# A change to a kernel

A Trainium2 kernel in raw Bass. Each change is traced through the code before it is run; then its result is given, and at the end why.

## The inputs

From the reference program:

~~~python
D_MODEL = 1024
BATCH = 1
SEQ = 256
DEPTH = 1
HEAD_DIM = 64
N_HEADS_A = D_MODEL // (2 * HEAD_DIM)
N_HEADS_B = D_MODEL // (2 * HEAD_DIM)
WIDTH_A = N_HEADS_A * HEAD_DIM
WIDTH_B = N_HEADS_B * HEAD_DIM
MIX_WIDTH = WIDTH_A + WIDTH_B
N_IDX_HEADS = 8
IDX_DIM = 64
TOPK_MAX = 256
D_FF = 2816
N_BUCKETS = 32
MAX_DISTANCE = 128
SPARSE_BLOCK = 32
SB_BLOCK = 128
N_SUBLAYERS = 3
N_MOD = 3 * N_SUBLAYERS
EPS = 1e-6
IN_SIZES = [WIDTH_A, WIDTH_A, WIDTH_A, N_IDX_HEADS * IDX_DIM, IDX_DIM, N_IDX_HEADS,
            WIDTH_B, WIDTH_B, WIDTH_B]
IN_COLS = sum(IN_SIZES)
IN_SPLITS = list(np.cumsum(IN_SIZES)[:-1])
DEPTH_2 = 2
N_A = DEPTH_2 // 2
N_B = DEPTH_2 - N_A
DIFF_HEADS = 8
DIFF_HEAD_DIM = 64
DIFF_V_DIM = 2 * DIFF_HEAD_DIM
DIFF_QK_WIDTH = DIFF_HEADS * 2 * DIFF_HEAD_DIM
DIFF_V_WIDTH = DIFF_HEADS * DIFF_V_DIM
MLA_HEADS = 8
MLA_NOPE = 128
MLA_ROPE = 64
MLA_V = 128
Q_LORA = 384
KV_LORA = 256
D_FF_2 = 4 * D_MODEL
ROPE_THETA = 10000.0
SUBLN_EPS = 1e-5
def setup_inputs(seed=0):
    out = dict(first_inputs(seed))
    for name, value in second_inputs(seed + 1).items():
        if name != "x":
            out[name + "_2"] = value
    return out
def setup_inputs(seed=0):
    import zlib
    import numpy as np
    out = dict(_drawn_inputs(seed))
    spreads = {}
    factors = {'g_out_b': 3.159,
     'attn_norm_g_2': 3.169,
     'lambda_q2_2': 8.0,
     'lambda_k2_2': 6.884,
     'subln_g_2': 4.569,
     'kv_in_norm_g_2': 8.0,
     'kv_norm_g_2': 8.0,
     'q_norm_g_2': 8.0,
     'mlp_norm_g_2': 2.743,
     'final_norm_g_2': 7.879,
     'lambda_q1_2': 6.194,
     'lambda_k1_2': 3.055}
    for name, (base, spread) in spreads.items():
        noise = np.random.default_rng([zlib.crc32(name.encode()), seed]).standard_normal(out[name].shape)
        drawn = base * np.exp(spread * noise) if base else spread * noise
        out[name] = __import__('jax').numpy.asarray(drawn.astype(out[name].dtype))
    for name, factor in factors.items():
        out[name] = (out[name] * factor).astype(out[name].dtype)
    return out
~~~

## The kernel

This version passes the check below. Parts that the changes do not touch are left out, as marked.

~~~python
from contextlib import ExitStack
import numpy as np
import concourse.bass as bass
from concourse import mybir
P = 128
D = 1024
T = 256
UW = 1024
CW = 2 * UW
NR = 5
NS = 5
NEG = -float(2 ** 100)
MASKED, TAKEN, BETWEEN = -1.0e38, -3.0e38, -2.0e38
EPS = 1e-6
DFF = 2816
# ... lines 16 to 39 left out
NEARLY = 256
LAST = 3
# ... lines 42 to 50 left out
def stream_plan():
    def spread(units, mods, wide=1.15):
        out, rest = [], [("ada", m) for m in mods for _ in range(8)]
# ... lines 54 to 68 left out
    rest = ffn("ffn0_", DFF // P, ("gate", "up"), 8)
# ... lines 70 to 86 left out
class Lane:
    def __init__(self, engine, sem):
        self.engine, self.sem = engine, sem
# ... lines 90 to 96 left out
    def do(self, op, *after):
        self.wait(*after)
        self.count += 1
        op(self.engine).then_inc(self.sem, 1)
        return self.sem, self.count
# ... lines 102 to 108 left out
    def last(self):
# ... lines 110 to 112 left out
        self.ap, self.free = ap, []
# ... lines 114 to 119 left out
        room.free = list(after)
# ... lines 121 to 130 left out
class Side:
    def __init__(self, width, gap=2, cost=0):
        self.width, self.gap, self.cost, self.now = width, gap, cost, 0
        self.waiting, self.active = [], []
    def add(self, part, when=lambda: True):
        self.waiting.append((part, when))
# ... lines 137 to 151 left out
    def nudge(self, time=1):
        self.now += time
        for _ in range(2):
            if self.active and self.active[0][0] <= self.now:
                self.advance(self.active.pop(0)[1])
            elif len(self.active) >= self.width or not self.begin():
                return
    def step(self, begin=True):
        self.now += 1
        if (begin or not self.active) and len(self.active) < self.width and self.begin():
            return
        at, part = self.active.pop(0)
        self.now = max(self.now, at)
        self.advance(part)
def build(nc, stream, x, c_row, cols, const, g_post, rel, lam, final_g, out):
    plan = stream_plan()
    with ExitStack() as ctx:
# ... lines 169 to 176 left out
        tmp = sb("tmp", [P, 2, D])
# ... lines 178 to 194 left out
        dg = sb("dg", [P, 2, P])
# ... lines 196 to 203 left out
        pacc = ctx.enter_context(nc.psum_tensor("pacc", [P, 4, 512], F32))
        scratch = nc.dram_tensor("bias_rows", [8, 384], F32).ap()
        pe = Lane(nc.tensor, sem("s_pe"))
        act = Lane(nc.scalar, sem("s_act"))
        dve = Lane(nc.vector, sem("s_dve"))
# ... lines 209 to 212 left out
        fix = [Room(pacc[:, b, :]) for b in range(4)]
        def open_fix(first=False):
            banks.items[:] = fix + banks.items if first else banks.items + fix
        def close_fix():
            for b in fix:
# ... lines 218 to 228 left out
        ident, ones = const_of("ident"), const_of("ones")
        pos = {"chunk": 0, "unit": 0, "used": 0, "split": 0}
        freed, ready, raw_free = {}, {}, {}
        hold = []
# ... lines 233 to 243 left out
        t_const = act.load(cst[:, 0:NEARLY], const[:, 0:NEARLY], s_k, 16)
# ... lines 245 to 249 left out
        def ada_unit(m, src, arrived):
            k = ada["n"][m]
            ada["n"][m] += 1
            t = dve.do(lambda e: e.scalar_tensor_tensor(src, src, 1.0, silu_c[:, :], ALU.mult, ALU.mult,
# ... lines 254 to 256 left out
        def feed(until=None, limit=100):
            while not hold and limit and pos["unit"] < (until or len(plan)):
                limit -= 1
                n, w = pos["unit"], pos["split"]
                kind = plan[n][0]
                c = n // 2
                arrived = (s_raw[c % NR], 16 * (c // NR + 1))
                src = raw[:, c % NR, (n % 2) * UW:(n % 2 + 1) * UW]
                if kind == "ada":
                    raw_free[n] = ada_unit(plan[n][1], src, arrived)
                elif kind == "pad":
                    raw_free[n] = []
                else:
                    if w >= NS and w - NS not in freed:
                        return
                    s, room = w % NS, freed.get(w - NS, [])
                    t_hi = act.do(lambda e: e.activation(whi[:, s, :], src, ACT.Copy), arrived, room)
                    t_lo = dve.do(lambda e: e.tensor_tensor(wlo[:, s, :], src, whi[:, s, :].bitcast(F32),
                                                            ALU.subtract), arrived, room, t_hi)
                    ready[w] = raw_free[n] = [t_hi, t_lo]
                    pos["split"] += 1
# ... lines 278 to 283 stand in the diff
                n = pos["used"]
                assert weights[n] == name, (weights[n], name)
                pos["used"] += 1
                self.n, self.ready, s = n, ready[n], n % NS
                self.hi, self.lo = whi[:, s, :], wlo[:, s, :]
            def part(self, a, b):
                return self.hi[:, a:b], self.lo[:, a:b]
            def release(self, tok):
                freed[self.n] = [tok]
        def products(outs, after, signal=True, between=None):
            tok = None
            for n, (o, pairs, start, stop) in enumerate(outs):
                for k, (lt, rh, late) in enumerate(pairs):
                    pe.wait(after, late)
                    for j, (a, b) in enumerate(((0, 0), (0, 1), (1, 0))):
                        first, last = k == 0 and j == 0, k == len(pairs) - 1 and j == 2
                        def op(e):
                            return e.matmul(o, lt[a], rh[b], start=start and first, stop=stop and last)
                        if last and n == len(outs) - 1 and signal:
                            tok = pe.do(op)
                        else:
                            pe.quiet(op)
                    if between is not None and k % 4 == 3 and k < len(pairs) - 1:
                        between()
            return tok
# ... lines 309 to 312 left out
        def busy(n):
            b = banks.take()
            for k in range(n):
                tk = put_last(b.ap[:, 0:P], identr[:, :], identr[:, :], True, b.free)
            banks.give(b, tk)
        class Parts:
            def __init__(self, hi, lo, at={}):
                self.hi, self.lo, self.t, self.at, self.half = hi, lo, {}, at, {}
            def rows(self, k):
                if k in self.at:
                    return self.at[k]
# ... lines 324 to 326 left out
        def block_T(o, unit, tiles, parts, after, between=None):
            pairs = [(unit.part(t * P, (t + 1) * P), parts.rows(k), parts.t[k]) for k, t in enumerate(tiles)]
            return products([(o, pairs, True, True)], [*unit.ready, *after], True, between)
        def last_units(names, meeting, cross, between=None):
            units, meets, done = [], [], [[None, None], [None, None]]
            order = [(n, 0, f) for n in range(LAST) for f in range(2)] + [(n, 1, f) for f in range(2) for n in range(LAST)]
            if not cross.halves:
                order = [(0, 0, 0), (0, 0, 1), (1, 0, 0), (1, 0, 1), (0, 1, 0), (2, 0, 0), (2, 0, 1), (1, 1, 0), (2, 1, 0),
                         (0, 1, 1), (1, 1, 1), (2, 1, 1)]
            for n, i, f in order:
# ... lines 337 to 342 left out
                done[i][f] = products([(fix[2 * i + f].ap, [(meet[i], units[n].part(f * 512, f * 512 + 512), late)],
                                        False, n == LAST - 1)], units[n].ready)
                if (i, f) == (1, 1):
                    units[n].release(done[1][1])
                if n == LAST - 1 and not cross.halves:
# ... lines 348 to 351 left out
        def rows_times(names, chunks, parts, beside=None, cross=None, between=None, lead=None):
            def pair(k):
                while k not in parts.t:
                    side.step()
                return [parts.tokens(k, i) for i in range(2)], parts.t[k]
            done, start = [[None, None], [None, None]], 0
            def unit_half(n, u, i, meet, late):
                after = list(u.ready)
                if n == 0:
                    after += fix[2 * i].free + fix[2 * i + 1].free
                for f in range(2):
                    done[i][f] = products([(fix[2 * i + f].ap, [(meet, u.part(f * 512, (f + 1) * 512), late)],
                                            n == 0, n == len(names) - 1)], after)
            if lead is not None:
                units, start = [], 4
                for i in range(2):
                    for n in range(start):
                        if i == 0:
                            units.append(Unit(names[n]))
                        k = chunks[n]
                        unit_half(n, units[n], i, parts.tokens(k, i), parts.half[k, i])
                        if i:
                            units[n].release(done[1][1])
                            feed()
                        elif n == 1:
                            lead()
                if beside:
                    beside()
            for n in range(start, len(names)):
                if cross is not None and n == len(names) - LAST:
                    hold.append(n)
                    return last_units(names[n:], lambda m: pair(chunks[n + m]), cross, between)
                meet, late = pair(chunks[n])
                u = Unit(names[n])
                for i in range(2):
                    unit_half(n, u, i, meet[i], late)
                    if between is not None:
                        between()
                u.release(done[1][1])
                if beside:
                    beside()
                feed()
            return done
# ... lines 395 to 397 left out
        def square_rows(i):
            t_sq.append(act.do(lambda e: e.activation(tmp[:, i, :], h[:, i, :], ACT.Square, accum_out=ssq[:, i:i + 1]),
# ... lines 400 to 413 left out
        t_idr = act.do(lambda e: e.activation(identr[:, :], ident, ACT.Copy), t_const)
        pe.wait(t_const, t_idr)
# ... lines 416 to 426 left out
        def rstd(ssq, n, eps, *after):
            w = ssq.shape[-1]
            v, r = new_stat(w), new_stat(w)
            if isinstance(eps, float):
                t = dve.do(lambda e: e.tensor_scalar(v, ssq, 1.0 / n, eps, ALU.mult, ALU.add), *after)
            else:
                t = dve.do(lambda e: e.scalar_tensor_tensor(v, ssq, 1.0 / n, eps, ALU.mult, ALU.add), *after)
            return r, power(r, v, t)
        def normed(src, dst, n, eps, *after):
            ssq = new_stat()
            t = act.do(lambda e: e.activation(dst, src, ACT.Square, accum_out=ssq), *after)
            r, t = rstd(ssq, n, eps, t)
            return dve.do(lambda e: e.tensor_scalar(dst, src, r, None, ALU.mult), t)
        dg_free = {0: [], 1: []}
        def diagonal(i, r, *after):
            return dve.do(lambda e: e.tensor_scalar(dg[:, i, :], ident, r, None, ALU.mult), *after, dg_free[i])
        def turn(src, chunks, after, by=None):
            held = [banks.take() for _ in range(chunks)]
            tok = {}
            for i in range(2):
                for c in range(chunks):
                    o, a = held[c].ap[:, i * P:(i + 1) * P], src[:, i, c * P:(c + 1) * P]
                    t = after[i][c * P // 512 if len(after[i]) > 1 else 0]
                    if by:
                        tok[c] = pe.do(lambda e: e.matmul(o, a, dg[:, i, :], start=True, stop=True), t, held[c].free)
                    else:
                        tok[c] = pe.do(lambda e: e.transpose(o, a, ident), t, held[c].free)
                if by:
                    dg_free[i] = [tok[chunks - 1]]
            return [(held[c], tok[c]) for c in range(chunks)]
        def part_scaled(held, outs, *after):
            last = {}
            for step in range(len(held) + len(outs) - 1):
                for n, (parts, scale) in enumerate(outs):
                    c = step - n
                    if 0 <= c < len(held):
                        b, tk = held[c]
                        chunk_parts(parts, c, b, last.get(c, tk), scale(c), *after, give=n == len(outs) - 1)
                        last[c] = parts.t[c][1]
        def chunk_parts(parts, k, b, tk, s=None, *after, give=True):
            hi, lo, o = parts.hi[:, k, :], parts.lo[:, k, :], b.ap[:, 0:T]
            if s is None:
                t1 = act.do(lambda e: e.activation(hi, o, ACT.Copy), tk, *after)
# ... lines 470 to 529 left out
        class Crossing:
            halves = True
# ... lines 532 to 586 left out
            def scale(self, i):
# ... lines 588 to 603 left out
            def scaled(self, i, *pairs):
                w = slice(i * P, i * P + P)
                for g in pairs:
                    b, tk = self.held[i][g]
                    for n, (parts, scale, shift, after) in enumerate(self.outs):
                        for c in range(2):
# ... lines 610 to 612 left out
                            else:
                                t = act.do(lambda e: e.activation(z[:, k, w], o, ACT.Identity, bias=shift(k),
                                                                  scale=scale(k)), tk, after())
# ... lines 616 to 640 left out
            def second(self, done):
# ... lines 642 to 670 left out
                self.scale(1)
                self.split(0, 3)
                hold.clear()
            def lead(self):
                feed(limit=1)
# ... lines 676 to 678 left out
                feed(limit=1)
                self.split(1, 1, 2, 3)
                feed()
        class Whole(Crossing):
            halves = False
# ... lines 684 to 688 left out
            def finish(self, first=False, limit=100):
                four = [banks.take() for _ in range(4)]
                held = fix[0:2] + four + fix[2:4] if first else four + fix
                tok = {}
                for i, c in ([(0, c) for c in range(7)] + [(1, c) for c in range(4)] + [(0, 7)] +
                             [(1, c) for c in range(4, 8)]):
                    tok[c, i] = pe.do(lambda e: e.transpose(held[c].ap[:, i * P:(i + 1) * P], h[:, i, c * P:(c + 1) * P],
                                                            ident), self.rows[i][c // 4], held[c].free)
                part_scaled([(b, tok[c, 1]) for c, b in enumerate(held)],
                            [(parts, scale) for parts, scale, _, _ in self.outs])
                hold.clear()
                close_fix()
                feed(None, limit)
        class Ending(Crossing):
            def final(self, i, f):
                w = slice(f * 512, f * 512 + 512)
                self.gated[i, f] = dve.do(lambda e: e.tensor_tensor(tmp[:, i, w], h[:, i, w], fg[:, w], ALU.mult),
# ... lines 706 to 713 left out
            def write(self, i):
                r, t = self.r[i]
                a, b = tmp[:, i, 0:512], tmp[:, i, 512:1024]
                t0 = act.do(lambda e: e.activation(a, a, ACT.Copy, scale=r), t, self.gated[i, 0])
                t1 = dve.do(lambda e: e.tensor_scalar(b, b, r, None, ALU.mult), t, self.gated[i, 1])
# ... lines 719 to 731 left out
        def hidden_steps(j, gate, up, held, tk):
# ... lines 733 to 739 left out
            t = dve.do(lambda e: e.tensor_tensor(hm[:, m, :], sg[:, m, :], up, ALU.mult), t, hid[m])
            for b in held:
                if b in fix:
# ... lines 743 to 746 left out
            t1 = act.do(lambda e: e.activation(hi, hm[:, m, :], ACT.Copy), t, free)
# ... lines 748 to 754 left out
        def first_two(names, parts, lag):
            held, units = [banks.take(), banks.take()], [Unit(n) for n in names]
            toks = [None, None]
            for step in range(8 + lag):
                for n, (b, u) in enumerate(zip(held, units)):
# ... lines 760 to 762 left out
                    toks[n] = products([(b.ap[:, 0:T], [(u.part(k * P, (k + 1) * P), parts.rows(k), parts.t[k])],
                                         k == 0, k == 7)], [*u.ready, *b.free], k == 7)
# ... lines 765 to 767 left out
        def rows_first(name, parts, lead):
            rows = arena[:, 10752:11776].rearrange("p (i w) -> p i w", i=2)
            done, ts = rows_times([(name + "r", k) for k in range(8)], range(8), parts, lead=lead), []
            for i in range(2):
                gate, up = fix[2 * i], fix[2 * i + 1]
                t = act.do(lambda e: e.activation(rows[:, i, :], gate.ap, ACT.Silu), done[i])
                t = dve.do(lambda e: e.tensor_tensor(rows[:, i, :], rows[:, i, :], up.ap, ALU.mult), t, done[i])
                gate.free, up.free = [t], [t]
                ts.append(t)
            def turned():
                now = {}
                for n, (hi, lo) in enumerate(((hhi, hlo), (mhi, mlo))):
                    b = banks.take()
                    for i in range(2):
                        for c in range(2):
                            j = 2 * n + c
                            tk = pe.do(lambda e: e.transpose(b.ap[:, c * T + i * P:c * T + i * P + P],
                                                             rows[:, i, j * P:(j + 1) * P], ident), ts[i], b.free)
                    z = b.ap.rearrange("p (c t) -> p c t", c=2)
                    free = hid["free"].pop(2 * n) + hid["free"].pop(2 * n + 1)
                    t1 = act.do(lambda e: e.activation(hi[:, 0:2, :], z, ACT.Copy), tk, free)
# ... lines 789 to 794 left out
        def feed_forward(name, blocks, gated, parts, cross, extra=None, made=(), ahead=None, turned=None):
# ... lines 796 to 798 left out
            for what, j in steps[:-LAST]:
                if what == "pair" and j == 5 and turned is not None:
                    now.update(turned())
                if what == "down":
# ... lines 803 to 805 left out
                    for i in range(2):
                        outs = [(fix[2 * i + f].ap, [(hidden_tokens(ps, i), u.part(f * 512, f * 512 + 512), pt)],
                                 j == 0, False) for f in range(2)]
                        after = list(u.ready)
                        if j == 0:
                            after += fix[2 * i].free + fix[2 * i + 1].free
                        done.append([products([o], after) for o in outs])
                    u.release(done[1][1])
                    hid["free"][ps] = [done[1][1]]
                    feed()
                elif j == 0:
# ... lines 817 to 823 left out
                    feed()
                elif j not in now:
# ... lines 826 to 832 left out
                    feed()
                    if j == blocks - 1:
                        hold.append(j)
# ... lines 836 to 839 left out
            last = range(blocks - LAST, blocks)
            last_units([(name + "down", n) for n in last],
                       lambda m: ([hidden_tokens(now[last[m]][0], i) for i in range(2)], now[last[m]][1]), cross)
            for n in last:
                hid["free"][now[n][0]] = [pe.last()]
        n1 = Parts(nhi, nlo)
        sc = [mod[:, 0:8], mod[:, 16:24]]
# ... lines 847 to 863 stand in the diff
            t_shift = dve.do(lambda e: e.tensor_tensor(sh[0][:, 0:1], adac[:, 0:1], b_shift[:, 0:1], ALU.add),
                             ada["done"][0, 0], t_cols)
            t_scale = dve.do(lambda e: e.scalar_tensor_tensor(sc[0][:, 0:1], adac[:, 8:9], g_pre[:, 0:1], gain[:, 0:1],
                                                              ALU.mult, ALU.add), ada["done"][1, 0], t_gain)
            return t_shift, t_scale
        def columns(k):
            t_shift = act.do(lambda e: e.activation(sh[0][:, k:k + 1], adac[:, k:k + 1], ACT.Identity,
                                                    bias=col("b_ada", k)), ada["done"][0, k], t_cols)
            t_scale = act.do(lambda e: e.activation(sc[0][:, k:k + 1], adac[:, 8 + k:9 + k], ACT.Identity,
                                                    bias=gain[:, k:k + 1], scale=col("g_pre", k)),
                             ada["done"][1, k], t_gain)
            return t_shift, t_scale
        def rest_of_rows():
            for c in range(1, 8):
                o, tk = zs[c]
                z = wk[:, 0:6, :].rearrange("p a b -> p (a b)")[:, c * T:(c + 1) * T]
                t = act.do(lambda e: e.activation(z, o, ACT.Copy), tk)
                fix[c // 2].free = [t]
                zs[c] = (z, t)
        by_column = [[(j, n) for n in range(2) for j in range(8)]] * 7 + [[(j, n) for j in range(8) for n in range(2)]]
# ... lines 884 to 889 stand in the diff
                feed(3)
# ... lines 891 to 901 stand in the diff
            for four in range(4):
                some = order[4 * four:4 * four + 4]
                passes = [(p, jn) for jn in some for p in ((0, 0), (1, 0), (0, 1))]
                if k == 0:
                    passes = [(p, jn) for p in ((0, 0), (0, 1), (1, 0)) for jn in some]
                left = {jn: 3 for jn in some}
                for (a, c), (j, n) in passes:
                    b, u = held[j], units[n]
                    w, o = u.part(j * P, (j + 1) * P), b.ap[:, n * T:(n + 1) * T]
                    pe.wait([u.ready[a]], [n1.t[k][c]], b.free if k == 0 else [])
                    left[j, n] -= 1
                    first, last = k == 0 and n == 0 and left[j, n] == 2, k == 7 and n == 1 and left[j, n] == 0
                    def op(e):
                        return e.matmul(o, w[a], x[c], start=first, stop=last)
                    done = left[j, n] == 0 and j == [a for a, m in order if m == n][-1]
                    if done or last:
# ... lines 918 to 920 left out
                        if last:
# ... lines 922 to 928 left out
        hold.clear()
        gate_turned[:] = [t_scale]
        feed()
# ... lines 932 to 944 left out
        def modulations(now=False):
            if todo and (todo[0][0], 7) in ada["done"]:
                seen.append(0)
                if now or len(seen) > 2:
                    seen.clear()
                    todo.pop(0)[1]()
                    if not now:
                        feed()
        s_sc, s_tab = sem("s_sc"), sem("s_tab")
        staged, table = arena[:, 6144:8192], arena[:, 10496:12544]
        def constants_and_table():
# ... lines 956 to 963 left out
            for c in range(3):
                s = float(c != 1)
                t_cau = act.do(lambda e: e.activation(causalr[:, c, :], const_of("causal"), ACT.Copy, scale=s), t_late)
                t_str = act.do(lambda e: e.activation(strictr[:, c, :], const_of("strict"), ACT.Copy, scale=s), t_late)
# ... lines 968 to 972 left out
            t = act.do(lambda e: e.activation(wk[0:8, 6, :], b.ap[0:8, 0:384], ACT.Copy), tk)
# ... lines 974 to 980 left out
            for n in range(4):
                b = banks.take()
                tk = put_last(b.ap, const_of("flip"), staged[:, n * 512:(n + 1) * 512], True, t_staged, b.free)
                t = act.do(lambda e: e.activation(table[:, n * 512:(n + 1) * 512], b.ap, ACT.Copy), tk)
# ... lines 985 to 994 left out
        cross = Crossing([(n1, lambda c: sc[1][:, c:c + 1], lambda c: sh[1][:, c:c + 1],
                           lambda: [got["sh1"], got["sc1"]])], 0, lambda: got["g0"], with_ln)
        feed_forward("ffn0_", DFF // P, True, n1, cross, during_ffn0, made, first_gates)
        def view(a, n, rest):
            return arena[:, a:a + n * rest].rearrange("p (n r) -> p n r", n=n)
# ... lines 1000 to 1002 left out
        side = Side(5)
# ... lines 1004 to 1007 left out
        def halved(o, b, s, after, turn=0):
            out = []
            for c in range(2):
                to, of = o[lohi[c], c, :], b[lohi[c], :]
                if (c + turn) % 2:
                    out.append(dve.do(lambda e: e.tensor_scalar(to, of, s, None, ALU.mult), after, t_zero))
                else:
                    out.append(act.do(lambda e: e.activation(to, of, ACT.Copy, scale=s), after, t_zero))
# ... lines 1016 to 1021 left out
        def transpose_p(p, t_p):
            b = banks.take()
            for n in range(3):
                o, a = b.ap[:, n * P:(n + 1) * P], p.ap[:, n * P:(n + 1) * P]
                tk = pe.do(lambda e: e.transpose(o, a, ident), t_p, b.free)
            rooms.give(p, tk)
            pt = rooms.take()
            t = act.do(lambda e: e.activation(pt.ap, b.ap[:, 0:3 * P], ACT.Copy), tk, pt.free)
            banks.give(b, t)
            return pt, t
        def times_v(pt, v, width, *after):
            b = banks.take()
            o = b.ap
            put(o[:, 0:width], pt.ap[:, 0:P], v[0], True, True, *after, b.free)
            put(o[:, width:2 * width], pt.ap[:, P:2 * P], v[0], True, False)
            tk = put_last(o[:, width:2 * width], pt.ap[:, 2 * P:3 * P], v[1])
# ... lines 1038 to 1051 left out
        def scaled_out(b, tk, rs, t_rs, width, at):
            for i in range(2):
                t = dve.do(lambda e: e.tensor_scalar(tmp[:, i, at:at + width], b.ap[:, width * i:width * (i + 1)],
                                                     rs[:, i:i + 1], None, ALU.mult), tk, t_rs)
# ... lines 1056 to 1062 left out
        def index_part():
            t_s = [None, None]
            for hh in range(8):
                while not ripe(8 + hh // 2):
# ... lines 1067 to 1073 left out
                for i in range(2):
# ... lines 1075 to 1077 left out
                    t_s[i] = dve.do(lambda e: e.scalar_tensor_tensor(
                        o, rl.ap[:, a:a + w], wi[:, 8 * i + hh:8 * i + hh + 1], base, ALU.mult, ALU.add),
# ... lines 1080 to 1150 left out
        done = rows_times([("in_v", k) for k in range(8)], range(8), n1, modulations, lead=cross.lead)
# ... lines 1152 to 1164 left out
        for i in range(2):
            b = banks.take()
            pairs = [(n1.tokens(k, i), u.part(k * 72, k * 72 + 72), []) for k in range(8)]
# ... lines 1168 to 1184 left out
        rest = [2]
        def ripe(*js):
            return all(j in t_q and side.now - born[j] >= rest[0] for j in js)
        o1 = Parts(nhi, nlo, {4: (mhi[:, 0, :], mlo[:, 0, :]), 5: (mhi[:, 1, :], mlo[:, 1, :]),
                              6: (mhi[:, 2, :], mlo[:, 2, :]), 7: (hhi[:, 0, :], hlo[:, 0, :])})
        def half_norm(i, a, t_in, junk):
# ... lines 1191 to 1194 left out
            return diagonal(i, r, t)
        def half_norms(a, t_in, free):
            return [half_norm(i, a, t_in, arena[:, free + 512 * i:free + 512 * i + 512]) for i in range(2)]
        def mixed(a, chunk, ts):
            for c in range(4):
                b = banks.take()
                for i in range(2):
                    tk = pe.do(lambda e: e.matmul(b.ap[:, i * P:(i + 1) * P], tmp[:, i, a + c * P:a + (c + 1) * P],
                                                  dg[:, i, :], start=True, stop=True), ts[i], b.free)
                    dg_free[i] = [tk]
                k = chunk + c
                (hi, lo), o, s = o1.rows(k), b.ap[:, 0:T], col("out_g", k)
                t1 = act.do(lambda e: e.activation(hi, o, ACT.Copy, scale=s), tk)
                t2 = dve.do(lambda e: e.scalar_tensor_tensor(lo, o, s, hi.bitcast(F32), ALU.mult, ALU.subtract), t1)
                o1.t[k] = [t1, t2]
                banks.give(b, t2)
        def half_out(a, chunk, t_in, junk):
            ts = half_norms(a, t_in, junk)
            yield 3
            mixed(a, chunk, ts)
            yield
        side.add(index_part(), lambda: ripe(8))
        for hh in range(8):
            side.add(stick_head(hh), lambda hh=hh: ripe(12 + hh // 2, 16 + hh // 2))
        side.add(half_out(512, 4, t_b, 4096), lambda: len(t_b) == 8 and len(t_sel) == 2)
        side.add(half_out(0, 0, t_a, 5120), lambda: len(t_a) == 8 and 7 in o1.t)
        for hh in range(8):
            side.add(sparse_head(hh), lambda hh=hh: ripe(hh // 2, 4 + hh // 2) and sel_at and side.now >= sel_at[0] + 3)
        for n, j in enumerate(IN_ORDER):
            if n == len(IN_ORDER) - 1:
                banks.retire(fix)
            b = banks.take()
            u = Unit(("in_t", j))
            tk = block_T(b.ap[:, 0:T], u, range(8), n1, b.free, side.nudge)
# ... lines 1229 to 1232 left out
            elif g == 1:
                t = [act.do(lambda e: e.activation(kaT[:, m, :], o, ACT.Copy), tk)]
            elif g == 2:
                t = halved(qiT[:, 2 * m:2 * m + 2, :], o, 1.0, tk)
            elif g == 3:
                t = [act.do(lambda e: e.activation(qbT[:, m, :], o, ACT.Copy, scale=0.125), tk)]
# ... lines 1239 to 1243 left out
            feed()
            t_q[j], born[j] = t, side.now
            side.nudge()
            modulations()
        while banks.leaving:
            side.step(False)
# ... lines 1250 to 1253 left out
        cross = Crossing([(n1, lambda c: sc[0][:, c:c + 1], lambda c: sh[0][:, c:c + 1],
                           lambda: [got["sh2"], got["sc2"]])], 1, lambda: got["g1"], with_silu)
        rows_times([("out", k) for k in OUT_ORDER], OUT_ORDER, o1, during_out, cross, side.nudge)
        t_out = [pe.last(), act.last(), dve.last()]
# ... lines 1258 to 1265 left out
        cross = Crossing([(n1, lambda c: col("attn_g", c), None, list)], 0, lambda: got["g2"], with_ln)
        feed_forward("ffn1_", DFF // P, True, n1, cross, modulations, (), other_gates, turned)
        early.close()
        n2 = Parts(sb("n2hi", [P, 8, T], F32R), sb("n2lo", [P, 8, T], F32R))
        g8 = mod[:, 32:33]
        t_g8 = dve.do(lambda e: e.tensor_scalar(g8, col("subln_g"), 1.0 - LAMBDA0, None, ALU.mult))
        cos, sin, rotm = const_of("cos"), const_of("sin"), const_of("rot")
        def diagonals_of(cross):
            return [diagonal(i, *cross.r[i]) for i in range(2)]
        def scaled_tables(ts, at):
            b = banks.take()
            for i, t in enumerate(ts):
                tk = pe.do(lambda e: e.matmul(b.ap[:, i * P:(i + 1) * P], ones, dg[:, i, :], start=True, stop=True), t, b.free)
                dg_free[i] = [tk]
            out = [arena[:, at:at + T], arena[:, at + T:at + 2 * T]]
            for o, a in zip(out, (cos, sin)):
                t = dve.do(lambda e: e.tensor_tensor(o, b.ap[:, 0:T], a, ALU.mult), tk)
            banks.give(b, t)
            return out[0], out[1], t
        def copied_by(a, b, n, factor, *after):
            r, t = factor
            if n % 2:
                return act.do(lambda e: e.activation(a, b, ACT.Copy, scale=r), t, *after)
            return dve.do(lambda e: e.tensor_scalar(a, b, r, None, ALU.mult), t, *after)
        xs = Rooms([Room(sg[:, n, :]) for n in range(2)])
        ys = Rooms([Room(hm[:, n, :]) for n in range(2)])
        def roped(o, b, tk, s, cos=cos, sin=sin, t_tables=None):
            xb, yb = xs.take(), ys.take()
            t = act.do(lambda e: e.activation(xb.ap, b.ap[:, 0:T], ACT.Copy, scale=s), tk, xb.free)
            t0 = pool.do(lambda e: e.tensor_tensor(yb.ap, xb.ap, cos, ALU.mult), t, yb.free, t_tables)
# ... lines 1296 to 1298 left out
            t = dve.do(lambda e: e.tensor_tensor(turned, b.ap[:, T:2 * T], sin, ALU.mult), tk,
                       [] if turned is o else t0, t_tables)
            banks.give(b, t)
            if turned is o:
                t = [dve.do(lambda e: e.tensor_tensor(o, o, yb.ap, ALU.add), t, t0)]
            else:
                t = [dve.do(lambda e: e.tensor_tensor(o[q, c, :], xb.ap[q, :], yb.ap[q, :], ALU.add), t, t0)
# ... lines 1306 to 1318 left out
        done = rows_times([("v", k) for k in range(8)], range(8), n1, during_v, lead=cross.lead)
        l4, lp = lrow.rearrange("p (a d) -> p a d", a=4), arena[:, 10496:10624].rearrange("p (a d) -> p a d", a=2)
        t = dve.do(lambda e: e.tensor_tensor(lp, l4[:, 0:4:2, :], l4[:, 1:4:2, :], ALU.mult), t_l)
        ls, le, nl = new_stat(2), new_stat(2), new_stat(1)
        t = dve.do(lambda e: e.tensor_reduce(ls, lp, AX_X, ALU.add), t)
# ... lines 1324 to 1327 left out
        for i in range(2):
            for f in range(2):
                t = copied_by(vd[:, i, f * 512:f * 512 + 512], fix[2 * i + f].ap, f, cross.r[i], done[i])
                fix[2 * i + f].free = [t]
# ... lines 1332 to 1335 left out
        def diff_head(hh):
            parts, held = [], [banks.take(), banks.take()]
            for b in held:
                masked(b, causalr)
            for c, b in enumerate(held):
                put(b.ap[:, 0:P], qT[:, 2 * hh + c, 0:P], kT[:, hh, 0:P], False, False, t_q[hh], t_q[8 + hh])
                tk = put_last(b.ap[:, P:3 * P], qT[:, 2 * hh + c, P:T], kT[:, hh, :])
                ex = rooms.take()
                sm, t_e = softmax_exp(b.ap, ex, tk)
                banks.give(b, *t_e)
                parts.append((ex, sm, t_e))
            (x0, s0, t0), (x1, s1, t1) = parts
            r0, r1 = new_stat(2), new_stat(2)
            t0 = dve.do(lambda e: e.reciprocal(r0, s0), t0)
            t1 = dve.do(lambda e: e.reciprocal(r1, s1), t1)
            t1 = dve.do(lambda e: e.tensor_scalar(r1, r1, nl, None, ALU.mult), t1, t_nl)
            ts = []
            for i in range(2):
                a, w = widths(i)
                t = dve.do(lambda e: e.tensor_scalar(x0.ap[:, a:a + w], x0.ap[:, a:a + w], r0[:, i:i + 1], None,
                                                     ALU.mult), t0)
                ts.append(dve.do(lambda e: e.scalar_tensor_tensor(x0.ap[:, a:a + w], x1.ap[:, a:a + w], r1[:, i:i + 1],
                                                                  x0.ap[:, a:a + w], ALU.mult, ALU.add), t, t1))
            rooms.give(x1, *ts)
            yield 4
            pt, t = transpose_p(x0, ts)
            yield
            b, tk = times_v(pt, [vd[:, i, P * hh:P * hh + P] for i in range(2)], P, t, t_v)
            ov, ds, ssq = rooms.take(), rooms.take(), new_stat(2)
            for i in range(2):
                to = (ov, ds)[i]
                t = act.do(lambda e: e.activation(to.ap[:, 2 * P:3 * P], b.ap[:, i * P:i * P + P], ACT.Square,
                                                  accum_out=ssq[:, i:i + 1]), tk, to.free)
            r, t = rstd(ssq, P, 1e-5, t)
            for i in range(2):
                t_ov = dve.do(lambda e: e.tensor_scalar(ov.ap[:, i * P:i * P + P], b.ap[:, i * P:i * P + P], r[:, i:i + 1],
                                                        None, ALU.mult), t, ov.free)
            banks.give(b, t_ov)
            rooms.give(ds, t)
            yield 4
            b = banks.take()
            for i in range(2):
                tk = pe.do(lambda e: e.transpose(b.ap[:, i * P:i * P + P], ov.ap[:, i * P:i * P + P], ident), t_ov, b.free)
            rooms.give(ov, tk)
# ... lines 1380 to 1387 stand in the diff
        for hh in range(8):
            for g in (0, 8):
                if hh == 7:
                    banks.retire(fix[2:4] if g else fix[0:2])
                b = banks.take()
                u = Unit(("qk", g + hh))
                tk = block_T(b.ap[:, 0:T], u, range(8), n1, b.free, side.nudge)
                u.release(tk)
                rope = roped(kT[:, hh, :] if g else qT[:, 2 * hh:2 * hh + 2, :], b, tk, 1.0 if g else 0.125, *by_r)
                next(rope)
                feed()
                side.nudge()
                side.soon(rope_end(g + hh, rope))
# ... lines 1401 to 1407 stand in the diff
            def extra():
                steps.append(0)
                if len(steps) == 8:
                    cross.norms(False)
            return extra
        cross, was = Whole([(n1, lambda c: col("kv_in_g", c), None, list),
                            (n2, lambda c: col("attn_g", 8 + c), None, list)], factor=cross), cross
        feed_forward("mlp0_", DFF2 // P, False, n1, cross, norms_later(was))
        cross.finish(True, 2)
        cross.norms()
        t_diag = diagonals_of(cross)
        eps_of = []
        for i in range(2):
            e_, (v, t) = new_stat(), cross.v[i]
# ... lines 1422 to 1443 stand in the diff
            if (name, f) == ("dq", 3):
                ckv, cq = Parts(hhi, hlo), Parts(mhi, mlo)
                part_scaled(turn(tmp[:, :, 0:T], 2, t_ckv), [(ckv, lambda c: col("kv_g", c))])
            feed()
# ... lines 1448 to 1456 stand in the diff
        u.release(tk)
        qn, kn, vm, qr = view(6144, 8, T), view(2048, 8, T), view(4096, 2, D), padded[:, 0:8, :]
# ... lines 1459 to 1465 stand in the diff
            for g in range(2):
                b = banks.take()
                for c in range(2):
                    k = 4 * g + 2 * c
                    tk = block_T(b.ap[:, c * T:(c + 1) * T], u, (k, k + 1), ckv, b.free)
                n = 4 * f + 2 * g
                if n == 0:
                    t_kr = next(rope)
                t = copied(kn[:, n:n + 2, :], b.ap.rearrange("p (c t) -> p c t", c=2), g, tk)
# ... lines 1475 to 1480 stand in the diff
        t_v = []
        for i in range(2):
            for f in range(2):
                t = copied(vm[:, i, f * 512:f * 512 + 512], fix[2 * i + f].ap, f, done[i])
                fix[2 * i + f].free = [t]
                t_v.append(t)
        open_fix()
        scale = 192.0 ** -0.5
        t_qn, t_qr, t_a = {}, {}, []
        t_q = t_qr
        def latent_head(hh):
# ... lines 1492 to 1503 left out
            for i in range(2):
                a, w = widths(i)
                t = dve.do(lambda e: e.tensor_scalar(ex.ap[:, a:a + w], ex.ap[:, a:a + w], rs[:, i:i + 1], None,
                                                     ALU.mult), t)
            yield 5
            pt, t = transpose_p(ex, t)
            yield 2.5
            b = banks.take()
            v = [vm[:, i, P * hh:P * hh + P] for i in range(2)]
            put(b.ap[:, 0:T], v[0], pt.ap[:, 0:T], True, False, t, t_v, b.free)
            tk = put_last(b.ap[:, P:T], v[1], pt.ap[:, T:3 * P])
            rooms.give(pt, tk)
# ... lines 1516 to 1522 stand in the diff
        units, pend = [], None
        for n, blk in enumerate(UQ_ORDER):
            if n == len(UQ_ORDER) - 3:
                banks.retire(fix)
            b = banks.take()
            for k in range(3):
# ... lines 1529 to 1533 left out
                tk = products([(b.ap[:, 0:T], [(u.part(w, w + P), cq.rows(k), cq.t[k])], k == 0, k == 2)],
                              [*u.ready, *b.free])
                if m % 8 == 7 or m == 35:
                    u.release(tk)
                    feed()
                if k == 1:
                    if pend is not None and blk % 2 and blk < 8:
                        t_qr[pend[0]], born[pend[0]] = next(pend[1]), side.now
                        pend = None
                    side.nudge(0.72)
            if blk < 8:
                born[8 + blk], t_qr[8 + blk] = side.now, []
                t_qn[blk] = t = (act.do(lambda e: e.activation(qn[:, blk, :], b.ap[:, 0:T], ACT.Copy, scale=scale), tk)
                                 if blk % 2 else
                                 dve.do(lambda e: e.tensor_scalar(qn[:, blk, :], b.ap[:, 0:T], scale, None, ALU.mult), tk))
                banks.give(b, t)
            else:
                rope = roped(qr[:, 2 * (blk - 8):2 * (blk - 8) + 2, :], b, tk, scale)
                next(rope)
                pend = (blk - 8, rope)
            side.nudge(0.36)
        while banks.leaving:
            side.step(False)
# ... lines 1557 to 1559 left out
        cross = Whole([(n1, lambda c: col("mlp_g", 8 + c), None, list)])
        rows_times([("o_b", k) for k in range(8)], range(8), o2, None, cross, lambda: side.nudge(1.4))
        t_fg = sp.load(fg, bass.AP(tensor=final_g.tensor, offset=final_g.offset, ap=[[0, P], [1, D]]), s_fg, 16,
                       pe.last(), act.last(), dve.last())
# ... lines 1564 to 1568 left out
def constants():
# ... lines 1570 to 1574 left out
    put("ident", np.eye(P))
# ... lines 1576 to 1604 left out
def lay_out(v):
# ... lines 1606 to 1627 left out
    src["o_a"] = v["w_o_a_2"][0].reshape(8, P, D)
    w = v["w_dkv_2"]
    src["dkv"] = w[:, 0:256].reshape(2, 4, P, 256).transpose(0, 2, 1, 3).reshape(2, P, 1024)
# ... lines 1631 to 1635 left out
    src["dq"] = v["w_dq_2"][0].reshape(4, 2, P, 384).transpose(0, 2, 1, 3).reshape(4, P, 768)
# ... lines 1637 to 1689 left out
~~~

## The check

Each version is built for the chip and then run in the instruction-level simulator with its race detector on. The run must end, and the outputs must be finite and agree with the reference within bounds. A version can fail by a data race, a semaphore race, a deadlock, NaN or inf, wrong values, a read of memory that it has not written, or a refusal by the build. The simulator fills memory that was never written with NaN and refuses most reads of bytes that still belong to an earlier tile.

## Change 1, to the kernel above

~~~diff
--- before.py
+++ after.py
@@ -278,6 +278,10 @@
                 pos["unit"] += 1
                 if n % 2:
                     load_chunk()
+        def feed_one():
+            hold.clear()
+            feed(limit=1)
+            hold.append(0)
         class Unit:
             def __init__(self, name):
                 feed()
@@ -847,17 +851,16 @@
         sh = [mod[:, 8:16], mod[:, 24:32]]
         gain = mod[:, 40:48]
         g_pre, b_shift, b_scale = (cl[:, COLS[n] + a:COLS[n] + a + 8] for n, a in (("g_pre", 0), ("b_ada", 0), ("b_ada", 8)))
-        busy(10)
         r, t = rstd(ssq, D, EPS, t_sq)
-        ts = [diagonal(i, r[:, i:i + 1], t, t_const) for i in range(2)]
+        ts = [dve.do(lambda e: e.tensor_scalar(tmp[:, 0, :], h[:, 0, :], r[:, 0:1], None, ALU.mult), t),
+              act.do(lambda e: e.activation(tmp[:, 1, :], h[:, 1, :], ACT.Copy, scale=r[:, 1:2]), t)]
         t_gain = dve.do(lambda e: e.scalar_tensor_tensor(gain, b_scale, 1.0, g_pre, ALU.add, ALU.mult), t_cols)
         zs = []
         for c in range(8):
             for i in range(2):
                 o = fix[c // 2].ap[:, (c % 2) * T + i * P:(c % 2) * T + i * P + P]
-                tk = pe.do(lambda e: e.matmul(o, h[:, i, c * P:(c + 1) * P], dg[:, i, :], start=True, stop=True), ts[i])
+                tk = pe.do(lambda e: e.transpose(o, tmp[:, i, c * P:(c + 1) * P], ident), ts[i])
             zs.append((fix[c // 2].ap[:, (c % 2) * T:(c % 2) * T + T], tk))
-        dg_free[0] = dg_free[1] = [tk]
         zs = [(o, zs[c | 1][1]) for c, (o, _) in enumerate(zs)]
         held = fix + [banks.take() for _ in range(4)]
         def first_columns():
@@ -884,6 +887,7 @@
         by_column[0] = [(j, n) for a in (4, 0) for n in range(2) for j in range(a, a + 4)]
         made = []
         for k in range(8):
+            hold.clear()
             feed(4 * k + 2)
             t_shift, t_scale = columns(k) if k else first_columns()
             if k == 0:
@@ -891,11 +895,11 @@
             for _ in shifted_chunk(k, zs[k], n1, sc[0][:, k:k + 1], sh[0][:, k:k + 1], t_shift, t_scale, by_act=True,
                                    lane=pool if 0 < k < 7 else dve):
                 pass
-            feed(4 * k + 4 if k < 7 else 34)
-            if k == 7:
-                hold.append(k)
+            feed(4 * k + 4)
             if k == 0:
                 rest_of_rows()
+            feed(4 * k + 8 if k < 7 else 34)
+            hold.append(k)
             units = [Unit(("ffn0_fg", k)), Unit(("ffn0_fu", k))]
             x = n1.rows(k)
             order = by_column[k]
@@ -1380,8 +1384,12 @@
             chunk_parts(n2, hh, b, tk, g8, t_g8)
         side = Side(5)
         born.clear()
+        halves = []
+        def between_halves():
+            halves.append(0)
+            side.nudge()
         for hh in range(8):
-            side.add(diff_head(hh), lambda hh=hh: ripe(hh, 8 + hh))
+            side.add(diff_head(hh), lambda hh=hh: ripe(hh, 8 + hh) and (hh < 6 or len(halves) > 1))
         def rope_end(at, rope):
             t_q[at], born[at] = next(rope), side.now
             yield
@@ -1401,7 +1409,7 @@
         while banks.leaving:
             side.step(False)
         cross = Whole([(n1, lambda c: col("mlp_g", c), None, list)])
-        rows_times([("o_a", k) for k in range(8)], range(8), n2, None, cross, side.nudge)
+        rows_times([("o_a", k) for k in range(8)], range(8), n2, None, cross, between_halves)
         cross.finish()
         def norms_later(cross):
             steps = []
@@ -1422,22 +1430,27 @@
             eps_of.append((e_, dve.do(lambda e: e.tensor_scalar(e_, v, EPS, None, ALU.mult), t)))
         feed()
         widths_kv, acc_of = {"dkv": (n1, 4, T, 0), "dq": (n2, 2, 384, 2)}, {}
+        def low_of(name, i):
+            return fix[i].ap[:, T:2 * T] if name == "dkv" else fix[2 + i].ap[:, 0:384]
         def low(name, f, u, i, last):
             parts, per, width, at = widths_kv[name]
-            b = fix[at + i]
+            b, o = fix[at + i], low_of(name, i)
             pairs = [(parts.tokens(per * f + k, i), u.part(k * width, (k + 1) * width), parts.t[per * f + k])
                      for k in range(per)]
-            acc_of[name, i] = products([(b.ap[:, 0:width], pairs, f == 0, f == last)], [*u.ready, *b.free])
-        def low_norm(done, accs, width, at):
+            acc_of[name, i] = products([(o, pairs, f == 0, f == last)],
+                                       [*u.ready, *(b.free if name == "dq" else [])])
+        def low_norm(done, name, accs, width, at):
             ts = []
             for i in range(2):
                 eps, t = eps_of[i]
-                t = normed(accs[i].ap[:, 0:width], tmp[:, i, at:at + width], width, eps, done[i], t)
+                t = normed(low_of(name, i), tmp[:, i, at:at + width], width, eps, done[i], t)
                 accs[i].free = [t]
                 ts.append([t])
             return ts
         for name, f, last in [("dkv", f, 1) for f in range(2)] + [("dq", f, 3) for f in range(4)]:
             u = Unit((name, f))
+            if (name, f) == ("dq", 2):
+                hold.append(0)
             for i in range(2):
                 low(name, f, u, i, last)
             u.release(pe.last())
@@ -1448,9 +1461,10 @@
             if (name, f) == ("dq", 1):
                 by_r = scaled_tables(t_diag, 11264)
             if (name, f) == ("dkv", 1):
-                t_ckv = low_norm([acc_of["dkv", i] for i in range(2)], fix[0:2], T, 0)
+                t_ckv = low_norm([acc_of["dkv", i] for i in range(2)], "dkv", fix[0:2], T, 0)
         done_q = [acc_of["dq", i] for i in range(2)]
-        t_cq = low_norm(done_q, fix[2:4], 384, 512)
+        t_cq = low_norm(done_q, "dq", fix[2:4], 384, 512)
+        feed_one()
         b = banks.take()
         u = Unit(("dkr", 0))
         tk = block_T(b.ap[:, 0:T], u, range(8), n1, b.free)
@@ -1459,7 +1473,7 @@
         kr = arena[:, 8192:8448]
         rope = roped(kr, b, tk, 1.0, *by_r)
         next(rope)
-        feed()
+        feed_one()
         t_kn = []
         for f in range(2):
             u = Unit(("ukn", f))
@@ -1475,6 +1489,7 @@
                 banks.give(b, t)
                 t_kn += [t, t]
             u.release(tk)
+            hold.clear()
             feed()
         part_scaled(turn(tmp[:, :, 512:896], 3, t_cq), [(cq, lambda c: col("q_g", c))])
         done = rows_times([("ukv", k) for k in range(2)], range(2), ckv)
@@ -1516,7 +1531,7 @@
             chunk_parts(o2, hh, b, tk)
         o2 = Parts(nhi, nlo)
         side = Side(5, 2, 0.8)
-        rest[0] = 2.5
+        rest[0] = 4
         born.clear()
         for hh in range(8):
             side.add(latent_head(hh), lambda hh=hh: hh in t_qn and ripe(8 + hh, hh // 2))
~~~

### Trace

1. The diff, hunk by hunk.
- `feed_one` is new: it clears `hold`, feeds one unit, then sets `hold`.
- The start drops `busy(10)` and the two diagonals. Normalised rows go to `tmp[:, 0, :]` (DVE) and `tmp[:, 1, :]` (ACT), then 16 PE transposes go into the fix banks. The `dg_free` assignment goes.
- The k loop clears `hold`, feeds to 4k+4, later to 4k+8 (34 at k=7), and holds on every k.
- `diff_head` 6 and 7 also need `len(halves) > 1`. The "o_a" pass uses `between_halves`.
- dkv accumulates in `fix[i].ap[:, T:2 * T]` without waiting on `b.free`. dq keeps its place and its wait.
- `hold` is set at ("dq", 2), with two `feed_one` calls and a clear in the ukn loop.
- `rest[0]` goes from 2.5 to 4.

2. Start, SBUF side. `square_rows` used `tmp[:, i, :]` as the Square output and `t_sq` holds those tokens. `rstd(ssq, D, EPS, t_sq)` waits on them, and both new writers wait on its `t`. This orders the overwrite of `tmp` and the reads of `h` and `r`. Row 0 is a DVE `tensor_scalar` with a [P,1] fp32 scalar; row 1 is an ACT Copy with a [P,1] scale. Both operand forms are legal in SBUF.

3. Start, PE side. Each transpose reads 128 columns of `tmp` after `ts[i]`, and `ident` is covered by `pe.wait(t_const, t_idr)`. `transpose(in, ident)` gives the turned rows that `h` times diagonal gave before. For c=0, i=0 the output is `fix[0]` columns 0:128; for c=7, i=1 it is `fix[3]` columns 384:512. All eight chunks are written in full. `zs[c | 1][1]` gives readers the token of the bank's last transpose, so no PE write overlaps a reader there.

4. Do removed tokens leave an orphan? `dg_free` starts as `{0: [], 1: []}`, and the start no longer reads `dg`, so a later `diagonal` owes it no wait. `busy` returned its own bank; nothing printed uses its result. `tmp` now has PE readers, but printed later writers of `tmp` follow products of later phases. The waits of the crossing's own squares are left out.

5. The k loop. The bounds 4k+2 and 4k+4 imply two ada units followed by two weight units per k. At k=0, feed(2), feed(4), then feed(8) also split w=2 and w=3. At k=3 feed(16) reaches w=9, and 9-5=4 belongs to k=2, already used; its release line lies in the omitted part. At k=7 feed(34) follows `hold.clear()`. The Units at k need w=2k and 2k+1, both fed before `hold.append(k)`. `columns(k+1)` needs ada entries that feed(4k+8) already issued. The added hold only stops further reading ahead. `rest_of_rows` issues the same ACT copies, still before the k=0 matmuls that wait `b.free`. Closed.

6. Heads 6 and 7. Can `side.step` meet an empty `active` with only gated heads waiting? Before "o_a", `while banks.leaving: side.step(False)` needs banks held by somebody. The printed part of `diff_head` gives back its score banks before its first yield, and gives the others before later yields. When every active part has ended, nothing in those lines keeps a fix bank. Then `pair(0)` needs only head 0. After n=0, `between()` has run twice, so `len(halves)` is 2 before `pair(1)`. `pair(6)` and `pair(7)` come later still. The gate cannot close a cycle. The bodies of the bank class and `begin` are left out.

7. Hold around dq. Let dq 2 be split number x. After dq 1 is released, freed reaches x-1, so feeding may reach x+4: dq 2, dq 3, dkr, ukn 0, ukn 1. Does the hold starve a Unit? dq 3 is x+1, dkr x+2, ukn 0 x+3, all ready. The first `feed_one` can split x+5, whose slot needs x, released in the loop. The second can split x+6, needing x+1, also released. `hold.clear()` then comes after the ukn 0 release, before ukn 1 (already x+4). Even a pad consuming a limit leaves these units ready. Closed.

8. dkv without `b.free`. `finish(True, 2)` puts chunk 0 in `fix[0]` and chunk 1 in `fix[1]`, columns 0:256. The new writes use columns 256:512, so bytes are disjoint. Old mlp0 data in the upper half had its readers covered: the PE waited `held[c].free` before the transposes into the same bank.

9. Is there a bank overlap? `part_scaled` with two outputs runs n1 c0, then n1 c1 and n2 c0, then n1 c2 and n2 c1. The first dkv matmul names `n1.t[0]` and `u.ready`. `n1.t[0]` does not cover n2's ACT and DVE reads of chunk 0. The Trainium skill's PSUM page says two engines on one bank and quadrant collide even at disjoint columns. So `u.ready` has to cover those reads. If dkv 0 is split by the feed after `part_scaled` (`feed(None, limit)` with limit 2, exactly the two dkv units), its ACT and DVE counts follow every read and the bank is ordered. If it was split before the hold, the collision is open. Which one holds depends on how many downs remain after the last mlp0 pair: with NS = 5, five or more outstanding downs fill every slot, while three leave two slots for dkv. The `steps` lines are left out, so this stays possible but not established.

10. dkv values. At f=0, start clears the bank's written-bits, not its data, so n2's source columns survive. At f=1 the matmul accumulates on columns 256:512, and no start in that bank intervenes: i=0 and i=1 use different banks. `low_norm` reads through `low_of` the same 256 columns, after `acc_of`. For dq the columns are 0:384 of `fix[2 + i]`, as before, with the wait on `b.free`.

11. Later users of `fix[0:2]`. `accs[i].free = [t]` replaces the n2 tokens. `t` is a DVE instruction issued after n2's DVE reads, and it depends on an ACT Square issued after n2's ACT reads. The page on the PSUM queues calls ACT and DVE strict FIFO, and each lane counter reaches its value only after the earlier increments. "ukv" therefore starts on idle banks.

12. `rest[0] = 4` delays when a latent head may begin. `now` grows by at least 0.72, 0.36 and 1.4 per nudge and by at least 1 per step, and each head's first wait is 5 units, so head 7 ripens while earlier heads are active. It changes issue order only; data waits stay as tokens.

13. Weighing. Start, k loop, heads, holds and dkv arithmetic all close. The riskiest new access is the dkv write to `fix[0]` and `fix[1]`: bytes are closed by `[:, T:2 * T]`, the bank only if `u.ready` follows the n2 reads, as the feed limit of 2 suggests. That leaves a real chance of a bank conflict. The forecast is a pass, with a PSUM bank conflict as the main alternative.

Verdict before the run: it passes the check (chance of passing: 66 in 100).

### Result

The version failed with a data race.

~~~text
PsumBankConflict: PSUM bank conflict (core 0): PE WRITE(pacc) and the earlier Activation READ(pacc) both use PSUM bank 4, partitions 0-31, and nothing orders them: the earlier instruction is Activation instruction #766 and engine PE is only synchronized with Activation instructions through #764.
Prior Instruction I-10972 : ACT Activation wait:S[s_dve]>=955 out=[dt.float32r@n2hi_set:[[2048, 128], [1, 256]]] in=[dt.float32@pacc_set:[[2048, 128], [1, 256]], 0, dt.float32@cl_set+104:[[151, 128], [1, 1]], 0] func=ActivationFunctionType.Copy  update:S[s_act]++1
Current Instruction I-11070 :  PE Matmult wait:S[s_dve]>=955 out=[dt.float32@pacc_set+256:[[2048, 128], [1, 256]]] in=[dt.float32r@whi_set:[[5120, 128], [1, 256]], dt.float32r@nhi_set:[[2048, 128], [1, 128]]] start_tensor_calc=True stop_tensor_calc=False tile_size=(128, 128) tile_position=(0, 0) 
~~~

## Trying a fix

Step 9 found it. The matmul into `pacc` 256:512 is ordered with Activation only through #764, while #766, the n2 copy reading `pacc` 0:256, shares PSUM bank 4. `u.ready` did not cover it. A repair can supply `b.free` to dkv; dq already has it.

~~~diff
--- before.py
+++ after.py
@@ -1439,5 +1439,5 @@
                      for k in range(per)]
             acc_of[name, i] = products([(o, pairs, f == 0, f == last)],
-                                       [*u.ready, *(b.free if name == "dq" else [])])
+                                       [*u.ready, *b.free])
         def low_norm(done, name, accs, width, at):
             ts = []
~~~

`finish` gives each bank back after its n2 copy, likely with the DVE token that follows the Activation copy, and both `fix[0]` and `fix[1]` then have their readers behind the wait. The kernel before the change waited on the same tokens, so no cycle is expected. dkv keeps its upper columns and every other hunk stays. The remaining risk is a later ordering that the moved feeds used to supply by chance. Chance of passing: 84 in 100.

The patched version passed the check.

The run confirms that dkv lacked the wait on `b.free`. The patch cures the fault, though it was not run on a chip. That `b.free` holds the token after the n2 copy rests on left-out lines, as the forecast says. It gives up the early start of dkv while n2 is still read. The upper columns stay but no longer spare a wait. No other printed place shows the slip, and no hunk was tested alone.

## Why change 1 failed

The deciding rule is on the Trainium skill's PSUM page: two engines must not use one bank and quadrant at once, even at disjoint columns. Before the change, the dkv products waited for `[*u.ready, *b.free]`, likely with the token of the bank's last reader in `b.free`. On a chip, an overlap would raise `PSUM_COLLISION` and could give the ScalarE read wrong data.

The trace in hindsight. Step 9 found the place and left the order open, though it already read the limit of 2 as "exactly the two dkv units". Step 13 then let "as the feed limit of 2 suggests" stand in for a proof and forecast a pass on it.

The printed lines do not support that. The order of `steps` is left out, so the number of downs outstanding at the hold is not shown. `feed()` runs just before `hold.append(j)` at the last pair, and step 9's own count leaves room for dkv 0 and 1 if three downs remain. A limit of 2 caps how many units are fed and says nothing about which come next.

The stronger test is of what each wait names. `Unit.ready` holds only tokens of the weight split, and `n1.t[0]` holds n1's copies. After `b.free` was dropped, no named wait ahead of the first dkv product was sure to cover n2's reads of the bank. Step 8's disjoint bytes hold but do not decide a bank conflict. n2's DVE read of chunk 0 was likely unordered too; no run shows it separately.

Step 5 has a slip that does not touch the failure. By its own pattern of two ada and two weight units per k, `feed(16)` reaches only w=7, and it is `feed(4 * k + 8)`, that is `feed(20)`, that reaches w=9 at k=3. The slot it needs, w=4, is still one used at k=2.

To carry over. When a change moves a PSUM write to free columns of a bank and drops the bank's free tokens, list every access by another engine, read or write, to the whole bank in the quadrants written, and find the wait that orders each. Do not accept weight-ready tokens whose age depends on how far the prefetch ran, unless the code shows that they always follow those accesses.
